# A change to a kernel

A Trainium2 kernel in Tile. Each change is traced through the code before it is run; then its result is given, and at the end why.

## The inputs

From the reference program:

~~~python
D_MODEL = 1024
BATCH = 1
SEQ = 256
DEPTH = 1
HEAD_DIM = 64
GRID_W = 64
NA_HEADS = 8
NA_WIN_ROWS = 8
NA_WIN_COLS = 16
NA_QCOL_BLOCK = 16
NA_KCOL_BLOCK = NA_QCOL_BLOCK + NA_WIN_COLS
DIL_CONFIGS = ((128, 1), (512, 4), (2048, 16))
DIL_HEADS_PER_GROUP = 4
DIL_N_GROUPS = len(DIL_CONFIGS)
DIL_QBLOCK = 64
ROT_DIM = HEAD_DIM // 4
ROPE_THETA = 500000.0
NA_WIDTH = NA_HEADS * HEAD_DIM
DIL_WIDTH = DIL_N_GROUPS * DIL_HEADS_PER_GROUP * HEAD_DIM
DIL_OUT_WIDTH = DIL_HEADS_PER_GROUP * HEAD_DIM
IN_WIDTH = 3 * NA_WIDTH + 3 * DIL_WIDTH + 2 * D_MODEL
PEER_HEADS = 8
PEER_NKEYS = 128
PEER_NEXPERTS = PEER_NKEYS * PEER_NKEYS
PEER_QDIM = 256
PEER_TOPK = 16
PEER_CHUNK = 256
PLE_DIM = 256
RMS_EPS = 1e-6
CHUNK = 64
Q_BLOCK = 128
MIX_WIDTH = D_MODEL
POOL_WIDTH = MIX_WIDTH // 2
POOL_WINDOWS = (2, 4, 8, 16)
POOL_GROUPS = len(POOL_WINDOWS)
POOL_GROUP_DIM = POOL_WIDTH // POOL_GROUPS
ATTN_WIDTH = MIX_WIDTH - POOL_WIDTH
DIFF_HEAD_DIM = 64
D_FF = 2816
EPS = 1e-6
def setup_inputs(seed=0):
    out = dict(first_inputs(seed))
    for name, value in second_inputs(seed + 1).items():
        if name != "x":
            out[name + "_2"] = value
    return out
def setup_inputs(seed=0):
    import zlib
    import numpy as np
    out = dict(_drawn_inputs(seed))
    spreads = {}
    factors = {'qk_norm_na': 3.072,
     'qk_norm_dil': 3.832,
     'norm_ple': 5.058,
     'lambda_q1_2': 2.919,
     'conv_b_2': 5.147,
     'pool_scale_2': 2.752,
     'attn_norm_g_2': 3.005,
     'norm_ffn_g_2': 3.534}
    for name, (base, spread) in spreads.items():
        noise = np.random.default_rng([zlib.crc32(name.encode()), seed]).standard_normal(out[name].shape)
        drawn = base * np.exp(spread * noise) if base else spread * noise
        out[name] = jnp.asarray(drawn.astype(out[name].dtype))
    for name, factor in factors.items():
        out[name] = (out[name] * factor).astype(out[name].dtype)
    return out
~~~

## The kernel

This version passes the check below. Parts that the changes do not touch are left out, as marked.

~~~python
from contextlib import ExitStack, contextmanager
import numpy as np
import concourse.bass as bass
import concourse.tile as tile
from concourse import mybir
from concourse._compat import with_exitstack
F32 = mybir.dt.float32
F32R = mybir.dt.float32r
F16 = mybir.dt.float16
BF = mybir.dt.bfloat16
I32 = mybir.dt.int32
U32 = mybir.dt.uint32
AF = mybir.ActivationFunctionType
OP = mybir.AluOpType
AX = mybir.AxisListType
PSUM = bass.MemoryType.PSUM
P = 128
S = 256
D = 1024
KD = D // P
EPS = 1e-6
NEG = -1.0e30
NKEY = 128
TOPK = 16
NROUTE = 48
NFIRST = 112
TAIL = 2
LJ = 1
TPLE = 3
TMIX = 3
RP = 2
PA = 2
PB = 2
PC = 0
PD = 1
PE_ = 2
PF = 1
# ... lines 38 to 41 left out
DP = 1
ROWAT = 1
DSQ = ((0, 0),)
EARLY = 4
HOOK = 3
ROW2 = 2
KORDER = (0, 2, 1, 3, 4, 6, 5, 7)
WARM = 8
QSTEP = 2
USTEP = 1
STEPS = (2, 1, 2)
WIDTH = (3, 6)
MIX_ORDER = (4, 5, 6, 0, 1, 2, 3, 7)
GSCALE = 16384.0
NPAIR = 22
G_MIX, G_FFN, G_PLE, G_MIX2, G_FFN2 = 0, 8, 16, 24, 32
QK_NA, QK_DIL, P_SCALE, A_GAIN, CONV_W, CONV_B = 40, 42, 44, 48, 52, 184
N_SMALL = 228
C_ID, C_BONE, C_INVF = 0, 128, 256
N_CONST = 257
ROW = [TOPK // (r + 1) for r in range(TOPK)]
OFF = [sum(ROW[:r]) for r in range(TOPK)]
NCAND = sum(ROW)
class HL:
    def __init__(self, hi, lo):
        self.hi, self.lo = hi, lo
    def __getitem__(self, i):
        return HL(self.hi[i], self.lo[i])
class Stream:
    def __init__(self, ctx, tc, nc, units, raw_bufs=4, part_bufs=3):
        self.tc, self.nc, self.units = tc, nc, units
        self.raw_bufs, self.ahead = raw_bufs, part_bufs - 1
        self.raw_pool = ctx.enter_context(tc.tile_pool(name="wraw", bufs=raw_bufs))
        self.part_pools = [ctx.enter_context(tc.tile_pool(name="wpart", bufs=part_bufs))]
        self.raw, self.part = {}, {}
        self.product = None
        self.loaded = self.split_to = self.used = 0
    def extend(self, ctx, bufs):
        self.part_pools.append(ctx.enter_context(self.tc.tile_pool(name="wpart2", bufs=bufs)))
        self.ahead += bufs
    def pieces(self, i, w):
        return [slice(0, w)] if i else [slice(0, w // 2), slice(w // 2, w)]
    def load(self, n):
        while self.loaded < min(n, len(self.units)):
            src = self.units[self.loaded]
            w = src.shape[1]
            r = self.raw_pool.tile([P, 1024], F32, name="wr", tag="wr")
            for c in self.pieces(self.loaded, w):
                self.nc.sync.dma_start(r[:, c], src[:, c])
            self.raw[self.loaded] = (r, w)
            self.loaded += 1
    def split(self, n):
        while self.split_to < min(n, len(self.units)):
            i = self.split_to
            self.load(i + 1)
            r, w = self.raw.pop(i)
            pool = self.part_pools[i % len(self.part_pools)]
            hi = pool.tile([P, 1024], F32R, name="wh", tag="wh")
            lo = pool.tile([P, 1024], F32R, name="wl", tag="wl")
            for c in self.pieces(i, w):
                self.last = [self.nc.scalar.activation(hi[:, c], r[:, c], AF.Copy).ins,
                             self.nc.vector.tensor_tensor(lo[:, c], r[:, c], hi[:, c].bitcast(F32), op=OP.subtract).ins]
            self.part[i] = HL(hi, lo)
            self.split_to += 1
            self.load(self.split_to + self.raw_bufs)
    @contextmanager
    def first(self):
        with ExitStack() as order:
            for e in self.last + ([] if self.product is None else [self.product]):
                order.enter_context(self.tc.issue_after(e))
            yield
    def get(self, ahead=None):
        i = self.used
        self.split(i + 1 + (self.ahead if ahead is None else ahead))
        self.used += 1
        return self.part.pop(i)
class Background:
    def __init__(self, stream):
        self.stream = stream
        self.jobs = []
        self.width = 1
    def add(self, gen):
        self.jobs.append(gen)
    def step(self, n=1):
        for _ in range(n):
            done = []
            for job in self.jobs[:self.width]:
                try:
                    with self.stream.first():
                        next(job)
                except StopIteration:
                    done.append(job)
            self.jobs = [j for j in self.jobs if j not in done]
    def drain(self):
        while self.jobs:
            self.step()
class Order:
    def __init__(self, tc, nc):
        self.tc, self.nc = tc, nc
        self.engines = [e.engine for e in (nc.tensor, nc.vector, nc.scalar)]
        self.start = self.stop = None
        self.last = {}
    def edge(self, after, before):
        info = mybir.DependencyInfo(mybir.DependencyClass.NoSync, mybir.DependencyReason.DATA)
        self.tc.add_manual_dep(after, before.name, info, reason="order")
    def in_turn(self, ins):
        for i, j in zip(ins, ins[1:]):
            self.edge(j.ins, i.ins)
    def begin(self):
        self.close()
        self.start, self.last = len(self.nc.cur_bb.bb.instructions), {}
    def end(self):
        if self.start is None:
            return
        for i in self.nc.cur_bb.bb.instructions[self.start:]:
            if i.engine in self.engines:
                if i.engine in self.last:
                    self.edge(i, self.last[i.engine])
                self.last[i.engine] = i
        self.start, self.stop = None, len(self.nc.cur_bb.bb.instructions)
    def close(self):
        if self.stop is None:
            return
        for i in self.nc.cur_bb.bb.instructions[self.stop:]:
            if i.engine in self.last and i.engine in self.engines[1:]:
                self.edge(i, self.last[i.engine])
        self.stop = None
def pause(n):
    for _ in range(n):
        yield
def run(gen):
    for _ in gen:
        pass
@with_exitstack
def block_kernel(ctx, tc, nc, a, out, dbg=None):
    TT, TS, STT, ACT = nc.vector.tensor_tensor, nc.vector.tensor_scalar, nc.vector.scalar_tensor_tensor, nc.scalar.activation
    MM = nc.tensor.matmul
    def debug(name, ap):
        if dbg is not None and name in dbg:
            nc.sync.dma_start(dbg[name], ap)
    cst = ctx.enter_context(tc.tile_pool(name="cst", bufs=1))
    keep = ctx.enter_context(tc.tile_pool(name="keep", bufs=1))
    pmm = ctx.enter_context(tc.tile_pool(name="pmm", bufs=2, space=PSUM))
    ptr = ctx.enter_context(tc.tile_pool(name="ptr", bufs=2, space=PSUM))
    def even(pool, shape, name, dtype=F32, bufs=None):
        t = pool.tile([P, 512 // (4 if dtype in (F32, U32) else 2)], dtype, name=name, **({} if bufs is None else {"bufs": bufs}))
        n = int(np.prod(shape))
        v = t[:, :n]
        if len(shape) > 1:
            v = v.rearrange("p (a b) -> p a b", a=shape[0])
        return v
    x = keep.tile([P, 2, D], F32, name="x")
    def load_x(n):
        for t in range(2):
            c = slice(n * 512, (n + 1) * 512)
            nc.sync.dma_start(x[:, t, c], a["x"][t][:, c])
    ident = cst.tile([P, P], F32, name="ident")
    nc.scalar.dma_start(ident, a["con"][:, :P])
    load_x(0)
    small = cst.tile([P, N_SMALL], F32, name="small")
    nc.scalar.dma_start(small, a["small"])
    nc.scalar.preload_act_table_set("natural_log_exp_and_others")
    eps = cst.tile([P, 1], F32, name="eps")
    nc.vector.memset(eps, EPS)
    ones = cst.tile([P, P], F32, name="ones")
    nc.vector.memset(ones, 1.0)
    p = ptr.tile([P, P], F32, name="warm", tag="mm")
    for i in range(WARM):
        nc.tensor.matmul(p, lhsT=ones, rhs=ones, start=True, stop=True)
    mhalf = cst.tile([P, 2], F32, name="mhalf")
    nc.vector.memset(mhalf, -0.5)
    identb = cst.tile([P, P], BF, name="identb")
    nc.vector.tensor_copy(identb, ident)
    sums = cst.tile([P, 8], F32, name="sums")
    cst.tile([P, 32], F32, name="room")
# ... lines 217 to 234 left out
    for g in range(NPAIR):
        units += [a["w_up"][g], a["w_up"][NPAIR + g]]
        if g > 2:
            units.append(a["w_down"][g - 3])
    units += [a["w_down"][g] for g in range(NPAIR - 3, NPAIR)]
    st = Stream(ctx, tc, nc, units, raw_bufs=4, part_bufs=3)
    st.load(1)
    load_x(1)
    st.load(4)
    bg = Background(st)
    order = Order(tc, nc)
    hT = HL(keep.tile([P, KD, S], F32R, name="h_hi"), keep.tile([P, KD, S], F32R, name="h_lo"))
    def mm3(o, l, r, start, stop):
        MM(o, lhsT=l.hi, rhs=r.hi, start=start, stop=False)
        MM(o, lhsT=l.hi, rhs=r.lo, start=False, stop=False)
        st.product = MM(o, lhsT=l.lo, rhs=r.hi, start=False, stop=stop).ins
    def split(dst, src):
        ins = ACT(dst.hi, src, AF.Copy)
        TT(dst.lo, src, dst.hi.bitcast(F32), op=OP.subtract)
        return ins
    def even_odd(ap):
        return ap.rearrange("p (t n) -> p n t", t=2)
    def in_order(ap):
        return ap.rearrange("p (n t) -> p n t", t=2)
    def rms_rstd(pool, small_pool=None):
        if small_pool is not None or isinstance(pool, type):
            own = small_pool or pool
            ss, rstd = own.tile([P, 2, 2], F32, name="ss"), own.tile([P, 2], F32, name="rstd")
        else:
            ss, rstd = even(pool, (2, 2), "ss"), even(pool, (2,), "rstd")
        for n in range(2):
            for t in range(2):
                junk = pool.tile([P, 512], BF, name=f"junk{int((n, t) in DSQ)}", bufs=1)
                c = slice(n * 512, (n + 1) * 512)
                if (n, t) in DSQ:
                    STT(junk, x[:, t, c], 1.0 / D, x[:, t, c], op0=OP.mult, op1=OP.mult, accum_out=ss[:, n, t:t + 1])
                else:
                    ACT(junk, x[:, t, c], AF.Square, scale=1.0 / 32, accum_out=ss[:, n, t:t + 1])
        STT(ss[:, 0, :], ss[:, 0, :], EPS, ss[:, 1, :], op0=OP.add, op1=OP.add)
        order.end()
        nc.gpsimd.tensor_tensor(rstd, ss[:, 0, :], mhalf, op=OP.pow)
        return rstd
    class Norm:
        def __init__(self, g0, ordered=False, second=None):
            self.g0, self.ordered, self.tiles, self.second = g0, ordered, {}, second
        def transposes(self, t, n):
            for k2 in (2 * n, 2 * n + 1):
                if k2 not in self.tiles:
                    if self.second is None and k2 >= 2:
                        p = pacc.tile([P, 512], F32, name=f"acc{2 * (k2 - 2)}")
                    else:
                        p = (ptr if k2 < 2 else self.second).tile([P, 512], F32, name="tr", tag="mm")
                    self.tiles[k2] = p.rearrange("p (j s) -> p j s", j=2)
                for j in range(2):
                    k = 2 * k2 + j
                    nc.tensor.transpose(self.tiles[k2][:, j, t * P:(t + 1) * P], x[:, t, k * P:(k + 1) * P], ident)
        def evacuate(self, n, part=slice(0, 4)):
            for k in KORDER[4 * n:4 * n + 4][part]:
                g = small[:, self.g0 + k:self.g0 + k + 1]
                src, dst = self.tiles[k // 2][:, k % 2, :], hT[:, k, :]
                if self.ordered:
                    src, dst = even_odd(src), HL(in_order(dst.hi), in_order(dst.lo))
                ACT(dst.hi, src, AF.Identity, scale=g)
                STT(dst.lo, src, g, dst.hi.bitcast(F32), op0=OP.mult, op1=OP.subtract)
        def rest(self):
            self.transposes(1, 1)
            self.evacuate(1)
    def token_row(pool, rstd, ordered=False):
        dg = pool.tile([P, 2, P], F32, name="dg", bufs=1)
        for t in range(2):
            TS(dg[:, t, :], ident, rstd[:, t:t + 1], None, op0=OP.mult)
        p = ptr.tile([P, S], F32, name="row", tag="mm")
        MM(p, lhsT=ones, rhs=dg, start=True, stop=True)
        row = pool.tile([P, S], F32, name="row", bufs=1)
        if ordered:
            ACT(in_order(row), even_odd(p), AF.Copy)
        else:
            ACT(row, p, AF.Copy)
        return row
    def rescale(pool, row, dst, bufs=2):
        for k in range(0, KD, 2):
            r = pool.tile([P, 2, S], F32, name="rsc", bufs=bufs)
            TT(r, hT.hi[:, k:k + 2, :].bitcast(F32), hT.lo[:, k:k + 2, :].bitcast(F32), op=OP.add)
            TT(r, r, row[:, None, :].to_broadcast([P, 2, S]), op=OP.mult)
            split(dst[:, k:k + 2, :], r)
            yield
    def feature_unit(o, w, rhs, half=None):
        for i, k in enumerate(KORDER):
            if i == HOOK and half is not None:
                half()
            mm3(o, w[:, k * P:(k + 1) * P], rhs[:, k, :], i == 0, i == KD - 1)
    def new_acc():
        return [pacc.tile([P, 512], F32, name=f"acc{i}") for i in range(4)]
    def token_unit(acc, w, lhs, k, first, last):
        for t in range(2):
            for n in range(2):
                mm3(acc[2 * t + n], lhs[:, k, t * P:(t + 1) * P], w[:, n * 512:(n + 1) * 512], first, last)
    def finish(acc, lhs_k, add, norm=None, tokens_first=False):
        if norm is not None:
            order.begin()
        ws = [st.get(len(lhs_k) - 1 - i) for i in range(len(lhs_k))]
        quarters = [(t, n) for t in range(2) for n in range(2)] if tokens_first else [(t, n) for n in range(2) for t in range(2)]
        for b, (t, n) in enumerate(quarters):
            for i, w in enumerate(ws):
                l, k = lhs_k[i]
                mm3(acc[2 * t + n], l[:, k, t * P:(t + 1) * P], w[:, n * 512:(n + 1) * 512], False, i == len(ws) - 1)
            add(t, n)
            if len(st.part_pools) > 1:
                st.split(st.used + max(1, b))
            elif b in (1, 3):
                st.split(st.used + b // 2 + 1)
            if norm is not None and b:
                if b == 3:
                    norm.evacuate(0, slice(EARLY, 4))
                norm.transposes(*quarters[b - 1])
                if b == 2:
                    norm.evacuate(0, slice(0, EARLY))
    def token_stage(acc, lhs, ks, add, norm, then={}, tail=None):
        tail = tail or TAIL
        for i, k in enumerate(ks[:-tail]):
            token_unit(acc, st.get(0 if i in then and not i else None), lhs, k, i == 0, False)
            if i in then:
                then[i]()
        finish(acc, [(lhs, k) for k in ks[-tail:]], add, norm)
    def add_to_x(acc):
        def add(t, n):
            c = slice(n * 512, (n + 1) * 512)
            TT(x[:, t, c], x[:, t, c], acc[2 * t + n], op=OP.add)
        return add
    with ExitStack() as ph:
        big = ph.enter_context(tc.tile_pool(name="b1", bufs=1))
        norm = Norm(G_MIX, second=ptr)
        for n in range(2):
            for t in range(2):
                if (t, n) != (1, 1):
                    norm.transposes(t, n)
            if n == 0:
                norm.evacuate(0)
        bones = big.tile([P, P], F32R, name="bones")
        rot = big.tile([P, 2, S], F32, name="rot")
        nc.sync.dma_start(rot, a["rot"])
        mask = big.tile([P, 2, 512], BF, name="mask")
        with tc.tile_pool(name="mraw", bufs=1) as nr:
            mraw = nr.tile([P, 1024], F32, name="mraw")
            nc.sync.dma_start(mraw, a["dil_mask"])
            nc.vector.tensor_copy(mask.rearrange("p a b -> p (a b)"), mraw)
            raw = nr.tile([P, P], F32, name="bones_raw")
            nc.sync.dma_start(raw, a["con"][:, C_BONE:C_BONE + P])
            ACT(bones, raw, AF.Copy)
        tiny = ph.enter_context(tc.tile_pool(name="t1", bufs=2))
        tiny.tile([P, 24], F32, name="room")
        wk = ph.enter_context(tc.tile_pool(name="w1", bufs=2))
        qkd = big.tile([P, 2, 6, S], F32, name="qkd")
        qka = big.tile([P, 2, 4, S], F32, name="qka")
        vv = big.tile([P, 2, 1280], F32, name="vv")
        gates = big.tile([P, 16, S], F32, name="gates")
        o_na = HL(big.tile([P, 4, S], F32R, name="ona_h"), big.tile([P, 4, S], F32R, name="ona_l"))
        o_dil = HL(big.tile([P, 2, S], F32R, name="odil_h"), big.tile([P, 2, S], F32R, name="odil_l"))
        banks = ExitStack()
        psc = banks.enter_context(tc.tile_pool(name="psc", bufs=2, space=PSUM))
        def head_norm(raw, sq, dst, g0, rope):
            ss = ptr.tile([P, 2, S], F32, name="tr", tag="mm")
            MM(ss, lhsT=bones, rhs=sq.hi, start=True, stop=False)
            MM(ss, lhsT=bones, rhs=sq.lo, start=False, stop=True)
            yield
            rs = wk.tile([P, 2, S], F32, name="rs")
            ACT(rs, ss, AF.Ln, scale=1.0 / 64, bias=eps)
            ACT(rs, rs, AF.Exp, scale=-0.5)
            qn = wk.tile([P, 2, S], F32, name="qn") if rope else dst
            for w in range(2):
                STT(qn[:, w, :], raw[:, w, :], small[:, g0 + w:g0 + w + 1], rs[:, w, :], op0=OP.mult, op1=OP.mult)
            yield
            if rope:
                r2 = wk.tile([P, 2, S], F32, name="r2")
                nc.vector.stream_shuffle(r2, qn, [i + 8 if i < 8 else i - 8 if i < 16 else i for i in range(32)])
                TT(qn, qn, rot[:, 0:1, :].to_broadcast([P, 2, S]), op=OP.mult)
                TT(r2, r2, rot[:, 1:2, :].to_broadcast([P, 2, S]), op=OP.mult)
                TT(dst, qn, r2, op=OP.add)
        def scores():
            return psc.tile([P, 1024], F32, name="sc")
        def dilated(cj):
            yield from pause(PA)
            both = [scores() for _ in range(2)]
            ins = []
            for qt in range(2):
                for sc in both:
                    ins.append(MM(sc[:, qt * 512:(qt + 1) * 512], lhsT=identb, rhs=mask[:, qt, :], start=True, stop=False))
            for qt in range(2):
                q = slice(qt * P, (qt + 1) * P)
                for g in range(3):
                    for h, sc in enumerate(both):
                        row = slice(64 * h, 64 * h + 64)
                        o = sc[:, qt * 512:(qt + 1) * 512]
                        o, keys = (o[:, :S], slice(0, S)) if g == 0 else (o[:, (g + 1) * P:(g + 2) * P], q)
                        ins.append(MM(o, lhsT=qkd[row, 0, 2 * g + cj, q], rhs=qkd[row, 1, 2 * g + cj, keys], start=False, stop=g == 2))
            order.in_turn(ins)
            yield
            rest = [dilated_rest(2 * cj + h, sc) for h, sc in enumerate(both)]
            for job in rest:
                bg.add(job)
                next(job)
        def dilated_rest(j, sc):
            po, cj = 64 * (j % 2), j // 2
            row = slice(po, po + 64)
            mx = tiny.tile([P, 8], F32, name="mx")
            nc.vector.tensor_reduce(mx[:, 0:2], sc.rearrange("p (a b) -> p a b", a=2), axis=AX.X, op=OP.max)
            TS(mx[:, 2:4], mx[:, 0:2], -0.125, None, op0=OP.mult)
            pr = wk.tile([P, 2, 512], F32, name="pr", tag="pr")
            for qt in range(2):
                ACT(pr[:, qt, :], sc[:, qt * 512:(qt + 1) * 512], AF.Exp, scale=0.125, bias=mx[:, 2 + qt:3 + qt], accum_out=mx[:, 4 + qt:5 + qt])
            nc.vector.reciprocal(mx[:, 6:8], mx[:, 4:6])
            for qt in range(2):
                TS(pr[:, qt, :], pr[:, qt, :], mx[:, 6 + qt:7 + qt], None, op0=OP.mult)
            yield from pause(1 + PB)
            pT = wk.tile([P, 4, S], F32, name="pT", tag="pT")
            for qt in range(2):
                p = ptr.tile([P, 4, P], F32, name="tr", tag="mm")
                for i in range(4):
                    nc.tensor.transpose(p[:, i, :], pr[:, qt, i * P:(i + 1) * P], ident)
                yield
                ACT(pT[:, :, qt * P:(qt + 1) * P], p, AF.Copy)
            yield from pause(PC)
            pv = ptr.tile([P, S], F32, name="pv", tag="mm")
            c = 512 + j * 64
            for kt in range(2):
                MM(pv[row, :], lhsT=vv[:, kt, c:c + 64], rhs=pT[:, kt, :], start=kt == 0, stop=False)
            for g in (1, 2):
                for t in range(2):
                    q = slice(t * P, (t + 1) * P)
                    MM(pv[row, q], lhsT=vv[:, t, c + g * S:c + g * S + 64], rhs=pT[:, g + 1, q], start=False, stop=g == 2 and t == 1)
            yield
            split(HL(o_dil.hi[row, cj, :], o_dil.lo[row, cj, :]), pv[row, :])
        def neighbourhood(hp):
            bias = wk.tile([P, 4, S], F32, name="pr", tag="pr")
            nc.sync.dma_start(bias, a["na_bias"][hp])
            yield
            yield from pause(PD)
            sc = scores()
            ins = []
            for qt in range(2):
                for hh in range(2):
                    i, po = 2 * hh + qt, 64 * hh
                    ins.append(MM(sc[:, i * S:(i + 1) * S], lhsT=qka[po:po + 64, 0, hp, qt * P:(qt + 1) * P],
                                  rhs=qka[po:po + 64, 1, hp, :], start=True, stop=True))
            order.in_turn(ins)
            yield
            pr = bias.rearrange("p a b -> p (a b)")
            STT(pr, sc, 0.125, pr, op0=OP.mult, op1=OP.add)
            mx = tiny.tile([P, 12], F32, name="mxn")
            nc.vector.tensor_reduce(mx[:, 0:4], pr.rearrange("p (a b) -> p a b", a=4), axis=AX.X, op=OP.max, negate=True)
            for i in range(4):
                ACT(pr[:, i * S:(i + 1) * S], pr[:, i * S:(i + 1) * S], AF.Exp, bias=mx[:, i:i + 1], accum_out=mx[:, 4 + i:5 + i])
            nc.vector.reciprocal(mx[:, 8:12], mx[:, 4:8])
            for i in range(4):
                TS(pr[:, i * S:(i + 1) * S], pr[:, i * S:(i + 1) * S], mx[:, 8 + i:9 + i], None, op0=OP.mult)
            yield from pause(1 + PE_)
            pT = wk.tile([P, 2, 2, S], F32, name="pTn", tag="pT")
            for hh in range(2):
                for qt in range(2):
                    p = ptr.tile([P, 2, P], F32, name="trn", tag="mm")
                    for kt in range(2):
                        c = (2 * hh + qt) * S + kt * P
                        nc.tensor.transpose(p[:, kt, :], pr[:, c:c + P], ident)
                    yield
                    ACT(pT[:, hh, :, qt * P:(qt + 1) * P], p, AF.Copy)
            yield from pause(PF)
            pv = ptr.tile([P, S], F32, name="pvn", tag="mm")
            for hh in range(2):
                for kt in range(2):
                    c = (2 * hp + hh) * 64
                    MM(pv[64 * hh:64 * hh + 64, :], lhsT=vv[:, kt, c:c + 64], rhs=pT[:, hh, kt, :], start=kt == 0, stop=kt == 1)
            yield
            neighbourhood.last = split(o_na[:, hp, :], pv)
        hP = mT = HL(big.tile([P, KD, S], F32R, name="hp_h"), big.tile([P, KD, S], F32R, name="hp_l"))
        for i, (c, n) in enumerate(((512, 512), (1024, 256), (0, 512))):
            ps = scores()
            per = 1024 // n
            for kk in range(KD // per):
                w = st.get(None if i or kk else 0)
                for kw in range(per):
                    k, cw = per * kk + kw, slice(kw * n, (kw + 1) * n)
                    for t in range(2):
                        mm3(ps[:, t * 512:t * 512 + n], hT[:, k, t * P:(t + 1) * P], w[:, cw], k == 0, k == 7)
                if i == 0 and kk == 0:
                    norm.rest()
                if i == 0 and kk == 1:
                    rstd = rms_rstd(wk, tiny)
            for t in range(2):
                ACT(vv[:, t, c:c + n], ps[:, t * 512:t * 512 + n], AF.Identity, scale=rstd[:, t:t + 1])
            if i == 0:
                run(rescale(wk, token_row(wk, rstd), hP))
        def heads(raw, sq, dst, g0, rope, jobs):
            yield from head_norm(raw, sq, dst, g0, rope)
            for job in jobs:
                bg.add(job)
        bg.width = WIDTH[0]
        late = ()
        for i in range(10):
            ps = pmm.tile([P, 2, S], F32, name="mm", tag="mm")
            for j in range(2):
                feature_unit(ps[:, j, :], st.get(), hP)
                if j == LJ:
                    run(late)
                bg.step(STEPS[0])
            raw = wk.tile([P, 2, S], F32, name="raw", bufs=3)
            ACT(raw, ps, AF.Copy)
            sf = wk.tile([P, 2, S], F32, name="sf")
            ACT(sf, ps, AF.Square)
            sq = HL(wk.tile([P, 2, S], F32R, name="sq_h"), wk.tile([P, 2, S], F32R, name="sq_l"))
            split(sq, sf)
            if i < 6:
                cj, g = divmod(i, 3)
                jobs = [dilated(cj)] if g == 2 else []
                late = heads(raw, sq, qkd[:, :, 2 * g + cj, :], QK_DIL, True, jobs)
            else:
                late = heads(raw, sq, qka[:, :, i - 6, :], QK_NA, False, [neighbourhood(i - 6)])
        for i in range(8):
            ps = pmm.tile([P, 2, S], F32, name="mm", tag="mm")
            for j in range(2):
                feature_unit(ps[:, j, :], st.get(), hP)
                if i == 0 and j == LJ:
                    run(late)
                bg.step(STEPS[1])
            ACT(gates[:, 2 * i:2 * i + 2, :], ps, AF.Copy)
        bg.drain()
        banks.close()
        banks = ExitStack()
        pacc = banks.enter_context(tc.tile_pool(name="pacc", bufs=1, space=PSUM))
        with tc.issue_after(neighbourhood.last.ins):
            for i in range(4):
                ACT(gates[:, i::4, :], gates[:, i::4, :], AF.Sigmoid)
        def branch(c):
            w = st.get()
            ps = pmm.tile([P, 2, S], F32, name="mm", tag="mm")
            for k in range(4):
                mm3(ps[:, 0, :], w[:, k * P:(k + 1) * P], o_na[:, k, :], k == 0, k == 3)
            for k in range(2):
                mm3(ps[:, 1, :], w[:, (4 + k) * P:(5 + k) * P], o_dil[:, k, :], k == 0, k == 1)
            m = wk.tile([P, 2, S], F32, name="mg")
            TT(m, ps, gates[:, c::8, :], op=OP.mult)
            ms = wk.tile([P, S], F32, name="ms")
            TT(ms, m[:, 0, :], m[:, 1, :], op=OP.add)
            split(mT[:, c, :], ms)
        acc = new_acc()
        for k in range(TAIL):
            branch(k)
        for k in range(KD - TAIL):
            branch(k + TAIL)
            token_unit(acc, st.get(), mT, k, k == 0, False)
        norm = Norm(G_FFN)
        finish(acc, [(mT, k) for k in range(KD - TAIL, KD)], add_to_x(acc), norm)
        debug("x1", x)
    with ExitStack() as ph:
        big = ph.enter_context(tc.tile_pool(name="b2", bufs=1))
        wk = ph.enter_context(tc.tile_pool(name="w2", bufs=2))
        G = big.tile([P, NFIRST, S], F32, name="G")
        sel = big.tile([P, S // 4, 4, 4], F16, name="sel")
        iota2 = big.tile([P, NKEY, 2], F16, name="iota2")
# ... lines 593 to 595 left out
        def scratch(n, shape=None, dtype=F32):
            v = work[:, used[0]:used[0] + n]
            used[0] += n
            if dtype != F32:
                v = v.bitcast(dtype)
            if shape is not None:
                names = "abcd"[:len(shape)]
                v = v.rearrange(f"p ({' '.join(names)}) -> p {' '.join(names)}", **dict(zip(names, shape)))
            return v
        class Scratch:
            @staticmethod
            def tile(shape, dtype, name, bufs=1):
                return scratch(int(np.prod(shape[1:])) // (2 if dtype == BF else 1), tuple(shape[1:]) if len(shape) > 2 else None, dtype)
# ... lines 609 to 617 left out
        sc = scratch(128, (8, TOPK))
# ... lines 619 to 629 left out
        def top16(src, vals, idx):
            nc.vector.max(vals[:, 0:8], src)
            nc.vector.max_index(idx[:, 0:8], vals[:, 0:8], src)
            nc.vector.match_replace(src, vals[:, 0:8], src, -3.0e38)
            nc.vector.max(vals[:, 8:16], src)
            nc.vector.max_index(idx[:, 8:16], vals[:, 8:16], src)
        def lists(i):
            for t in range(2):
                for j in range(2):
                    yield
                    top16(sS[t][:, 2 * i + j, :], vs[t][:, i, j, :], ixs[t][:, i, j, :])
        def scores(i):
            p = ptr.tile([P, 2, 2, NKEY], F32, name="trs", tag="mm")
            for t in range(2):
                for j in range(2):
                    MM(p[:, t, j, :], lhsT=qT[:, 2 * i + j, t * P:(t + 1) * P], rhs=kT[:, j, :], start=True, stop=True)
            for t in range(2):
                ACT(sS[t][:, 2 * i:2 * i + 2, :], p[:, t], AF.Identity, scale=rstd[:, t:t + 1])
            bg.add(lists(i))
        normed = ExitStack()
        hp = normed.enter_context(tc.tile_pool(name="hp", bufs=1))
        hP = HL(hp.tile([P, KD, S], F32R, name="hp_h"), hp.tile([P, KD, S], F32R, name="hp_l"))
        bg.width = 1
        for i in range(8):
            ps = pmm.tile([P, 2, S], F32, name="mm", tag="mm")
# ... lines 655 to 671 left out
        def tree(m, out):
            for n in (8, 4, 2):
                TT(m[:, :, :n], m[:, :, :n], m[:, :, n:2 * n], op=OP.add)
            TT(out, m[:, :, 0], m[:, :, 1], op=OP.add)
        def routing(t):
# ... lines 677 to 717 left out
            p = ptr.tile([P, 2, P], F16, name="tri", tag="mm")
            for i in range(2):
                nc.tensor.transpose(p[:, i, :], ids[:, i].rearrange("p k h -> p (k h)"), identh)
            pg = ptr.tile([P, P], F32, name="trr", tag="mm")
# ... lines 722 to 729 left out
        def gate_group(g, n):
            sl = slice(4 * g, 4 * g + 4)
            o = wk.tile([P, 4, 2, NKEY, 2], F16, name="onehot", tag="act")
# ... lines 733 to 737 left out
            p = ptr.tile([P, 4, NKEY], F32, name="trg", tag="mm")
# ... lines 739 to 748 left out
        def slot(i):
            return G[:, i, :] if i < NFIRST else G2[:, i - NFIRST, :]
        done = 0
        for i in range(NKEY):
            ps = pacc.tile([P, 512], F32, name=f"acc{i % 6 - 2}") if i % 6 > 1 else pmm.tile([P, 512], F32, name="mm", tag="mm")
# ... lines 754 to 762 left out
            if i == 7:
                normed.close()
                G2 = ph.enter_context(tc.tile_pool(name="G2", bufs=1)).tile([P, NKEY - NFIRST, S], F32, name="G2")
            n = 4 * done
            if n:
                ge = wk.tile([P, S], F32, name="ge")
# ... lines 769 to 781 left out
        held = []
        for i in range(NKEY):
            if i % 2 == 0:
                av = wk.tile([P, 2, 2, S], F32R, name="av", tag="act")
# ... lines 786 to 791 left out
        norm = Norm(G_PLE, second=pmm)
# ... lines 793 to 796 left out
    tab = tables.enter_context(tc.tile_pool(name="tables", bufs=1))
    trig = tab.tile([P, 2, S], F32, name="trig")
# ... lines 799 to 802 left out
    band = tab.tile([P, 4, 2, S], F32, name="band")
    pw = tab.tile([P, 4, P], F32, name="pw")
    def make_tables():
        invf = even(tab, (1,), "invf")
        nc.sync.dma_start(invf, a["con"][:, C_INVF:])
        posi = tab.tile([P, S], I32, name="posi")
        nc.sync.dma_start(posi, a["positions"].partition_broadcast(P))
        ang = tab.tile([P, S], F32, name="ang")
        nc.vector.tensor_copy(ang, posi)
        TS(ang, ang, invf, None, op0=OP.mult)
        rnd = tab.tile([P, S], F32, name="rnd")
        TS(rnd, ang, float(np.float32(1.0 / (2.0 * np.pi))), None, op0=OP.mult)
        TS(rnd, rnd, 12582912.0, None, op0=OP.add)
        TS(rnd, rnd, -12582912.0, None, op0=OP.add)
        rest = 2.0 * np.pi
# ... lines 818 to 821 left out
        wrap = tab.tile([P, S], F32, name="wrap")
# ... lines 823 to 829 left out
        lamr = tab.tile([P, 4, 64], F32, name="lamr")
# ... lines 831 to 837 left out
        cm = tab.tile([P, P], F32, name="cm")
# ... lines 839 to 844 left out
    with ExitStack() as ph:
        big = ph.enter_context(tc.tile_pool(name="b3", bufs=1))
        wk = ph.enter_context(tc.tile_pool(name="w3", bufs=2))
        pp = big.tile([P, 4, 512], F32, name="pp")
        def embed():
            praw = big.tile([P, 2, S], F32, name="praw")
            nc.sync.dma_start(praw, a["p"])
            pT = HL(big.tile([P, 2, S], F32R, name="p_h"), big.tile([P, 2, S], F32R, name="p_l"))
            split(pT, praw)
            wp = [st.get(1), st.get(1)]
            for i in range(4):
                t, n = divmod(i, 2)
                ps = pmm.tile([P, 512], F32, name="pp", tag="mm")
                for k in range(2):
                    mm3(ps, pT[:, k, t * P:(t + 1) * P], wp[k][:, n * 512:(n + 1) * 512], k == 0, k == 1)
                ACT(pp[:, i, :], ps, AF.Copy)
        acc = new_acc()
        sg = big.tile([P, 4, 512], F32, name="sg")
        rstd = None
        def begin():
            nonlocal rstd
            order.end()
            norm.rest()
            rstd = rms_rstd(wk)
            make_tables()
        def add(t, n):
            i, c = 2 * t + n, slice(n * 512, (n + 1) * 512)
            ACT(sg[:, i, :], acc[i], AF.Sigmoid, scale=rstd[:, t:t + 1])
            TT(sg[:, i, :], sg[:, i, :], pp[:, i, :], op=OP.mult)
            TT(x[:, t, c], x[:, t, c], sg[:, i, :], op=OP.add)
# ... lines 875 to 877 left out
    with ExitStack() as ph:
        big = ph.enter_context(tc.tile_pool(name="b4", bufs=1))
        wk = ph.enter_context(tc.tile_pool(name="w4", bufs=2))
        qk = big.tile([P, 2, 4, S], F32, name="qk")
        vp = big.tile([P, 2, 2, 512], F32, name="vp")
        mix = HL(big.tile([P, KD, S], F32R, name="mx_h"), big.tile([P, KD, S], F32R, name="mx_l"))
        def rope(raw, dst):
            r2 = wk.tile([P, 2, S], F32, name="r2")
            nc.vector.stream_shuffle(r2, raw, [i ^ 16 for i in range(32)])
            r1 = wk.tile([P, 2, S], F32, name="r1")
            TT(r1, raw, trig[:, 0:1, :].to_broadcast([P, 2, S]), op=OP.mult)
            TT(r2, r2, trig[:, 1:2, :].to_broadcast([P, 2, S]), op=OP.mult)
            TT(dst, r1, r2, op=OP.add)
        def differential(h):
            yield from pause(D0)
            base = psc.tile([P, 2, 512], F32, name="sc")
# ... lines 894 to 906 left out
            for qt in range(2):
# ... lines 908 to 912 left out
                pr = wk.tile([P, 2, e], F32, name=f"prd{qt}")
# ... lines 914 to 921 left out
            p = ptr.tile([P, 3, P], F32, name="tra", tag="mm")
# ... lines 923 to 926 left out
            aT = wk.tile([P, 3, P], F32, name="aT")
            ACT(aT, p, AF.Copy)
            yield from pause(1 + D2)
            po_ = ptr.tile([P, 2, P], F32, name="tro", tag="mm")
# ... lines 931 to 936 left out
            on = wk.tile([P, 2, P], F32, name="on")
# ... lines 938 to 944 left out
            p = ptr.tile([P, S], F32, name="trx", tag="mm")
# ... lines 946 to 948 left out
            of = wk.tile([P, S], F32, name="of")
            TS(even_odd(of), in_order(p), small[:, A_GAIN + h:A_GAIN + h + 1], 1.0 - lam_init, op0=OP.mult, op1=OP.mult)
            split(mix[:, 4 + h, :], of)
        def pooling(g):
            p = ptr.tile([P, S], F32, name="trp", tag="mm")
# ... lines 954 to 956 left out
            dT = wk.tile([P, S], F32, name="dT")
            ACT(dT, p, AF.Copy)
            yield from pause(1 + DP)
            p = ptr.tile([P, S], F32, name="trq", tag="mm")
            MM(p, lhsT=pw[:, g, :], rhs=dT, start=True, stop=True)
            yield
            of = wk.tile([P, S], F32, name="of")
            TS(of, p, small[:, P_SCALE + g:P_SCALE + g + 1], None, op0=OP.mult)
            split(mix[:, g, :], of)
        def token_block(then={}):
            ps = pmm.tile([P, 2, S], F32, name="mm", tag="mm")
# ... lines 968 to 981 left out
        def to_values(which, c, ps):
            for t in range(2):
                ACT(vp[:, which, t, c * S:(c + 1) * S], ps[:, t, :], AF.Identity, scale=rstd[:, t:t + 1])
        def begin2():
            nonlocal rstd
            norm2.rest()
            rstd = rms_rstd(wk)
        def rows2():
            nonlocal rstd
            row = token_row(wk, rstd, True)
            p = ptr.tile([P, 2, P], F32, name="trr", tag="mm")
            for t in range(2):
                nc.tensor.transpose(p[:, t, :], row[:, t * P:(t + 1) * P], ident)
            rstd = even(wk, (2,), "rstdn")
            nc.vector.tensor_copy(rstd, p[:, :, 0])
            TT(trig, trig, row[:, None, :].to_broadcast([P, 2, S]), op=OP.mult)
        bg.width = WIDTH[1]
# ... lines 999 to 1001 left out
        psc = banks.enter_context(tc.tile_pool(name="psc", bufs=2, space=PSUM))
# ... lines 1003 to 1005 left out
        for h in range(4):
            ps = pmm.tile([P, 2, S], F32, name="mm", tag="mm")
# ... lines 1008 to 1010 left out
            raw = wk.tile([P, 2, S], F32, name="raw", bufs=3)
# ... lines 1012 to 1023 left out
        pacc = banks.enter_context(tc.tile_pool(name="pacc", bufs=1, space=PSUM))
        debug("mix", mix.hi.bitcast(F32))
        acc = new_acc()
        norm = Norm(G_FFN2, ordered=True)
        token_stage(acc, mix, MIX_ORDER, add_to_x(acc), norm, tail=TMIX)
        debug("x4", x)
    tables.close()
    with ExitStack() as ph:
        big = ph.enter_context(tc.tile_pool(name="b5", bufs=1))
        wk = ph.enter_context(tc.tile_pool(name="w5", bufs=2))
        fg = big.tile([P, D], F32, name="fg")
        nc.sync.dma_start(fg, a["final_g"].partition_broadcast(P))
        acc = new_acc()
        def up(j, g):
            ps = (ptr if j else pmm).tile([P, 1, S], F32, name="up", tag="mm")
            first = g == 0 and j == 0
            feature_unit(ps[:, 0, :], st.get(0 if first else None), hT, norm.rest if first else None)
            return ps[:, 0, :]
        def gated(g, pair):
            ys = []
            for j, ps in enumerate(pair):
                ct = j * NPAIR + g
                taps = [small[:, CONV_W + 3 * ct + i:CONV_W + 3 * ct + i + 1] for i in range(3)]
                u = wk.tile([P, S], F32, name=f"u{j}")
                TT(u, ps, row, op=OP.mult)
                y = wk.tile([P, S], F32, name=f"y{j}")
# ... lines 1050 to 1053 left out
            sl = wk.tile([P, S], F32, name="sl")
            ACT(sl, ys[0], AF.Silu)
            sm = wk.tile([P, S], F32, name="sm")
            TT(even_odd(sm), in_order(sl), in_order(ys[1]), op=OP.mult)
            f = HL(wk.tile([P, 1, S], F32R, name="f_h", bufs=4), wk.tile([P, 1, S], F32R, name="f_l", bufs=4))
# ... lines 1059 to 1076 left out
        held = [(f, 0) for f in fs[NPAIR - TAIL:]]
        order.close()
        ss = even(big, (2, 2), "ss_out")
        rstd = even(big, (2,), "rstd_out")
        ys = [wk.tile([P, D], F32, name="yo") for _ in range(2)]
        def add(t, n):
            add_to_x(acc)(t, n)
            c = slice(n * 512, (n + 1) * 512)
            junk = wk.tile([P, 512], BF, name="junk")
            ACT(junk, x[:, t, c], AF.Square, scale=1.0 / 32, accum_out=ss[:, t, n:n + 1])
            TT(ys[t][:, c], x[:, t, c], fg[:, c], op=OP.mult)
            if n == 0:
                return
            TS(ss[:, t, 0:1], ss[:, t, 0:1], ss[:, t, 1:2], EPS, op0=OP.add, op1=OP.add)
            nc.gpsimd.tensor_tensor(rstd[:, t:t + 1], ss[:, t, 0:1], mhalf[:, 0:1], op=OP.pow)
            for i in range(2) if t else ():
                TS(ys[i][:, :512], ys[i][:, :512], rstd[:, i:i + 1], None, op0=OP.mult)
                ACT(ys[i][:, 512:], ys[i][:, 512:], AF.Identity, scale=rstd[:, i:i + 1])
                for c in (slice(0, 512), slice(512, D)):
                    nc.sync.dma_start(out[i][:, c], ys[i][:, c])
        finish(acc, held, add, tokens_first=True)
        debug("x5", x)
    banks.close()
EVEN_ODD = np.concatenate([np.arange(0, S, 2), np.arange(1, S, 2)])
ROPE = np.tile(np.concatenate([np.arange(16) + o for o in (0, 32, 16, 48)]), 2)
def _cols(w):
    k, n = w.shape
    return w.reshape(k // P, P, n // P, P).transpose(2, 1, 0, 3).reshape(n // P, P, k)
def _blocks(w, c=S):
    n, k = w.shape[1], 1024 // c
    return w.reshape(KD // k, k, P, n // c, c).transpose(3, 0, 2, 1, 4).reshape(n // c * (KD // k), P, k * c)
def _per_partition(v):
    return np.asarray(v).reshape(-1, P).T
# ... lines 1110 to 1144 left out
    row, col = np.divmod(np.arange(S), 64)
# ... lines 1146 to 1166 left out
    rot = np.zeros((P, 2, S), np.float32)
# ... lines 1168 to 1180 left out
def kernel(**inputs):
    import concourse.bacc as bacc
    from concourse.bass_utils import run_bass_kernel_spmd
    arrays = _arrays(inputs)
    nc = bacc.Bacc("TRN2", target_bir_lowering=False, num_devices=1)
    a = {n: nc.dram_tensor(f"in_{n}_dram", v.shape, mybir.dt.from_np(v.dtype), kind="ExternalInput").ap() for n, v in arrays.items()}
    out = nc.dram_tensor("out_0_dram", (2, P, D), F32, kind="ExternalOutput").ap()
    with tile.TileContext(nc) as tc:
        block_kernel(tc, nc, a, out)
    r = run_bass_kernel_spmd(nc, [{f"in_{n}_dram": v for n, v in arrays.items()}], core_ids=[0])
    return r.results[0]["out_0_dram"].transpose(1, 0, 2).reshape(1, S, D)
~~~

## The check

Each version is built for the chip and then run in the instruction-level simulator with its race detector on. The run must end, and the outputs must be finite and agree with the reference within bounds. A version can fail by a data race, a semaphore race, a deadlock, NaN or inf, wrong values, a read of memory that it has not written, or a refusal by the build. The simulator fills memory that was never written with NaN and refuses most reads of bytes that still belong to an earlier tile. Tile gives a tile its slot at its first write; tiles of one tag take their slots in the order in which the code first writes them, while other ready work may be reordered; a deadlock over slots is found when the kernel is built. The race detector takes semaphore waits and drains, with what follows from them, as order. Queue order serves between TensorE's matmuls and transposes, except in the row-tile case below; on another engine it does not order a compute instruction's write after an earlier compute instruction's read, whatever the distance. It also counts as data races, when nothing orders them, two engines on one PSUM bank and 32-partition quadrant, reads included; two matmuls from different row tiles of one tiling mode into one bank and quadrant; and two Pool instructions in which different Q7 cores both read or both write the same 16 partitions, the cores being counted from each operand's start partition. A wait on an engine's compute instruction covers its earlier compute instructions. Most reads of SBUF or PSUM bytes last written under another tensor's name are refused, padding included.

## Change 1, to the kernel above

~~~diff
--- before.py
+++ after.py
@@ -29,7 +29,7 @@
 TPLE = 3
 TMIX = 3
 RP = 2
-PA = 2
+PA = 4
 PB = 2
 PC = 0
 PD = 1
@@ -47,10 +47,11 @@
 ROW2 = 2
 KORDER = (0, 2, 1, 3, 4, 6, 5, 7)
 WARM = 8
+FILL = 5
 QSTEP = 2
 USTEP = 1
 STEPS = (2, 1, 2)
-WIDTH = (3, 6)
+WIDTH = (2, 6)
 MIX_ORDER = (4, 5, 6, 0, 1, 2, 3, 7)
 GSCALE = 16384.0
 NPAIR = 22
@@ -80,7 +81,7 @@
         self.part_pools.append(ctx.enter_context(self.tc.tile_pool(name="wpart2", bufs=bufs)))
         self.ahead += bufs
     def pieces(self, i, w):
-        return [slice(0, w)] if i else [slice(0, w // 2), slice(w // 2, w)]
+        return [slice(0, w)] if i > 1 else [slice(0, w // 2), slice(w // 2, w)]
     def load(self, n):
         while self.loaded < min(n, len(self.units)):
             src = self.units[self.loaded]
@@ -238,7 +239,7 @@
             units.append(a["w_down"][g - 3])
     units += [a["w_down"][g] for g in range(NPAIR - 3, NPAIR)]
     st = Stream(ctx, tc, nc, units, raw_bufs=4, part_bufs=3)
-    st.load(1)
+    st.load(2)
     load_x(1)
     st.load(4)
     bg = Background(st)
@@ -277,6 +278,7 @@
     class Norm:
         def __init__(self, g0, ordered=False, second=None):
             self.g0, self.ordered, self.tiles, self.second = g0, ordered, {}, second
+            self.last = {}
         def transposes(self, t, n):
             for k2 in (2 * n, 2 * n + 1):
                 if k2 not in self.tiles:
@@ -287,7 +289,7 @@
                     self.tiles[k2] = p.rearrange("p (j s) -> p j s", j=2)
                 for j in range(2):
                     k = 2 * k2 + j
-                    nc.tensor.transpose(self.tiles[k2][:, j, t * P:(t + 1) * P], x[:, t, k * P:(k + 1) * P], ident)
+                    self.last[n] = nc.tensor.transpose(self.tiles[k2][:, j, t * P:(t + 1) * P], x[:, t, k * P:(k + 1) * P], ident)
         def evacuate(self, n, part=slice(0, 4)):
             for k in KORDER[4 * n:4 * n + 4][part]:
                 g = small[:, self.g0 + k:self.g0 + k + 1]
@@ -372,13 +374,12 @@
                 norm.evacuate(0)
         bones = big.tile([P, P], F32R, name="bones")
         rot = big.tile([P, 2, S], F32, name="rot")
-        nc.sync.dma_start(rot, a["rot"])
         mask = big.tile([P, 2, 512], BF, name="mask")
-        with tc.tile_pool(name="mraw", bufs=1) as nr:
-            mraw = nr.tile([P, 1024], F32, name="mraw")
+        def constants():
+            mraw, raw = gates[:, 0:4, :].rearrange("p a b -> p (a b)"), gates[:, 4, :P]
+            nc.sync.dma_start(rot, a["rot"])
             nc.sync.dma_start(mraw, a["dil_mask"])
             nc.vector.tensor_copy(mask.rearrange("p a b -> p (a b)"), mraw)
-            raw = nr.tile([P, P], F32, name="bones_raw")
             nc.sync.dma_start(raw, a["con"][:, C_BONE:C_BONE + P])
             ACT(bones, raw, AF.Copy)
         tiny = ph.enter_context(tc.tile_pool(name="t1", bufs=2))
@@ -392,6 +393,8 @@
         o_dil = HL(big.tile([P, 2, S], F32R, name="odil_h"), big.tile([P, 2, S], F32R, name="odil_l"))
         banks = ExitStack()
         psc = banks.enter_context(tc.tile_pool(name="psc", bufs=2, space=PSUM))
+        p = psc.tile([P, 1024], F32, name="sc")
+        order.in_turn([norm.last[0]] + [nc.tensor.matmul(p[:, :P], lhsT=ones, rhs=ones, start=True, stop=True) for _ in range(FILL)])
         def head_norm(raw, sq, dst, g0, rope):
             ss = ptr.tile([P, 2, S], F32, name="tr", tag="mm")
             MM(ss, lhsT=bones, rhs=sq.hi, start=True, stop=False)
@@ -429,41 +432,38 @@
                         ins.append(MM(o, lhsT=qkd[row, 0, 2 * g + cj, q], rhs=qkd[row, 1, 2 * g + cj, keys], start=False, stop=g == 2))
             order.in_turn(ins)
             yield
-            rest = [dilated_rest(2 * cj + h, sc) for h, sc in enumerate(both)]
-            for job in rest:
-                bg.add(job)
-                next(job)
-        def dilated_rest(j, sc):
-            po, cj = 64 * (j % 2), j // 2
-            row = slice(po, po + 64)
-            mx = tiny.tile([P, 8], F32, name="mx")
-            nc.vector.tensor_reduce(mx[:, 0:2], sc.rearrange("p (a b) -> p a b", a=2), axis=AX.X, op=OP.max)
-            TS(mx[:, 2:4], mx[:, 0:2], -0.125, None, op0=OP.mult)
-            pr = wk.tile([P, 2, 512], F32, name="pr", tag="pr")
+            prs = []
+            for sc in both:
+                mx = tiny.tile([P, 8], F32, name="mx")
+                nc.vector.tensor_reduce(mx[:, 0:2], sc.rearrange("p (a b) -> p a b", a=2), axis=AX.X, op=OP.max)
+                TS(mx[:, 2:4], mx[:, 0:2], -0.125, None, op0=OP.mult)
+                pr = wk.tile([P, 2, 512], F32, name="pr", tag="pr")
+                for qt in range(2):
+                    ACT(pr[:, qt, :], sc[:, qt * 512:(qt + 1) * 512], AF.Exp, scale=0.125, bias=mx[:, 2 + qt:3 + qt], accum_out=mx[:, 4 + qt:5 + qt])
+                nc.vector.reciprocal(mx[:, 6:8], mx[:, 4:6])
+                for qt in range(2):
+                    TS(pr[:, qt, :], pr[:, qt, :], mx[:, 6 + qt:7 + qt], None, op0=OP.mult)
+                prs.append(pr)
+            yield from pause(1 + PB)
+            pTs = [wk.tile([P, 4, S], F32, name="pT", tag="pT") for _ in prs]
             for qt in range(2):
-                ACT(pr[:, qt, :], sc[:, qt * 512:(qt + 1) * 512], AF.Exp, scale=0.125, bias=mx[:, 2 + qt:3 + qt], accum_out=mx[:, 4 + qt:5 + qt])
-            nc.vector.reciprocal(mx[:, 6:8], mx[:, 4:6])
-            for qt in range(2):
-                TS(pr[:, qt, :], pr[:, qt, :], mx[:, 6 + qt:7 + qt], None, op0=OP.mult)
-            yield from pause(1 + PB)
-            pT = wk.tile([P, 4, S], F32, name="pT", tag="pT")
-            for qt in range(2):
-                p = ptr.tile([P, 4, P], F32, name="tr", tag="mm")
-                for i in range(4):
-                    nc.tensor.transpose(p[:, i, :], pr[:, qt, i * P:(i + 1) * P], ident)
+                ps = [ptr.tile([P, 4, P], F32, name="tr", tag="mm") for _ in prs]
+                for p, pr in zip(ps, prs):
+                    for i in range(4):
+                        nc.tensor.transpose(p[:, i, :], pr[:, qt, i * P:(i + 1) * P], ident)
                 yield
-                ACT(pT[:, :, qt * P:(qt + 1) * P], p, AF.Copy)
+                for p, pT in zip(ps, pTs):
+                    ACT(pT[:, :, qt * P:(qt + 1) * P], p, AF.Copy)
             yield from pause(PC)
             pv = ptr.tile([P, S], F32, name="pv", tag="mm")
-            c = 512 + j * 64
-            for kt in range(2):
-                MM(pv[row, :], lhsT=vv[:, kt, c:c + 64], rhs=pT[:, kt, :], start=kt == 0, stop=False)
-            for g in (1, 2):
-                for t in range(2):
-                    q = slice(t * P, (t + 1) * P)
-                    MM(pv[row, q], lhsT=vv[:, t, c + g * S:c + g * S + 64], rhs=pT[:, g + 1, q], start=False, stop=g == 2 and t == 1)
-            yield
-            split(HL(o_dil.hi[row, cj, :], o_dil.lo[row, cj, :]), pv[row, :])
+            ins = []
+            for i, (g, kt, q) in enumerate([(0, 0, slice(0, S)), (0, 1, slice(0, S))] + [(g, t, slice(t * P, (t + 1) * P)) for g in (1, 2) for t in range(2)]):
+                for h, pT in enumerate(pTs):
+                    c = 512 + (2 * cj + h) * 64 + g * S
+                    ins.append(MM(pv[64 * h:64 * h + 64, q], lhsT=vv[:, kt, c:c + 64], rhs=pT[:, g + 1 if g else kt, q], start=i == 0, stop=i == 5))
+            order.in_turn(ins)
+            yield
+            split(o_dil[:, cj, :], pv)
         def neighbourhood(hp):
             bias = wk.tile([P, 4, S], F32, name="pr", tag="pr")
             nc.sync.dma_start(bias, a["na_bias"][hp])
@@ -499,10 +499,12 @@
                     ACT(pT[:, hh, :, qt * P:(qt + 1) * P], p, AF.Copy)
             yield from pause(PF)
             pv = ptr.tile([P, S], F32, name="pvn", tag="mm")
-            for hh in range(2):
-                for kt in range(2):
+            ins = []
+            for kt in range(2):
+                for hh in range(2):
                     c = (2 * hp + hh) * 64
-                    MM(pv[64 * hh:64 * hh + 64, :], lhsT=vv[:, kt, c:c + 64], rhs=pT[:, hh, kt, :], start=kt == 0, stop=kt == 1)
+                    ins.append(MM(pv[64 * hh:64 * hh + 64, :], lhsT=vv[:, kt, c:c + 64], rhs=pT[:, hh, kt, :], start=kt == 0, stop=kt == 1))
+            order.in_turn(ins)
             yield
             neighbourhood.last = split(o_na[:, hp, :], pv)
         hP = mT = HL(big.tile([P, KD, S], F32R, name="hp_h"), big.tile([P, KD, S], F32R, name="hp_l"))
@@ -519,10 +521,12 @@
                     norm.rest()
                 if i == 0 and kk == 1:
                     rstd = rms_rstd(wk, tiny)
+                if i == 0 and kk == 2:
+                    constants()
+                if i == 1 and kk == 0:
+                    run(rescale(wk, token_row(wk, rstd), hP))
             for t in range(2):
                 ACT(vv[:, t, c:c + n], ps[:, t * 512:t * 512 + n], AF.Identity, scale=rstd[:, t:t + 1])
-            if i == 0:
-                run(rescale(wk, token_row(wk, rstd), hP))
         def heads(raw, sq, dst, g0, rope, jobs):
             yield from head_norm(raw, sq, dst, g0, rope)
             for job in jobs:
~~~

### Trace

1. Hunks in diff order:
 - `PA` goes from 2 to 4, `FILL = 5` is new, and `WIDTH[0]` goes from 3 to 2. These set background timing only.
 - `pieces` halves units 0 and 1. `st.load(2)` now precedes `load_x(1)`.
 - `Norm.last` keeps the last transpose for each n.
 - The `mraw` pool is removed. `constants()` stages the mask and bones in `gates[:, 0:4, :]` and `gates[:, 4, :P]`, and also loads `rot`.
 - Five fill matmuls write one `psc` tile "sc", chained after `norm.last[0]`.
 - `dilated` and `dilated_rest` are merged. One job now holds two sc, two pr and two pT tiles, plus two `ptr` tiles at once. Both heads share one `pv`.
 - The `neighbourhood` PV matmuls are interleaved over hh and ordered.
 - `constants()` is called at i=0, kk=2. `rescale` moves to i=1, kk=0.

2. Does `pieces` agree between its two users? `load` and `split` both call it with the unit index, so unit 1 is loaded and split as 0:512 and 512:1024. `self.last` holds the second piece's pair. The halves cover the tile.

3. Norm and fill. The first loop runs transposes (0,0), (1,0) and (0,1), so `norm.last[0]` exists and is the (1,0) one. The fill writes `p[:, :128]`, fp32 ones by ones, into PSUM with start and stop set. That is legal, as in the warm-up. Nothing reads the tile, so its slot frees after the fifth matmul. PSUM holds pmm 2, ptr 2 and psc 2×2 = 8 banks, unchanged.

4. `constants()`. Is `gates` bound when it runs? It is created before the value loop, and the call is at kk=2 of 0..3 (n=512, per=2). `mraw` covers 4×256 = 1024 columns, all written by DMA before `tensor_copy` reads them. `raw` is 128 columns, written before `ACT(bones, raw, AF.Copy)`. The first uses of `bones`, `rot` and `mask` are in `head_norm` at i=1 of the head loop and in `dilated`, both later. The gate loop later overwrites all 16 rows of `gates` under the same name, and Tile tracks the write after read. This closes.

5. Moved `rescale`. The i=0 `ACT(vv...)` uses `rstd` from kk=1. At i=1, kk=0, `token_row` takes a `ptr` tile. `hP` is first read in the head loop, after all of this. `hT` is only read. Nothing is missing.

6. New PV chain. For each h, items i=0..5 are kt 0 and 1 over all 256 columns, then (g,t) halves. `start` is set only at i=0, on rows 64h..64h+63. Those are quadrants 0-1 for h=0 and 2-3 for h=1. The Trainium skill's PSUM page says `first_mm` clears the bank only over the quadrants written, so the other head's start does not clear this head's bits. All 128 rows of `pv` are written before `split(o_dil[:, cj, :], pv)`. `HL.__getitem__` passes the tuple on. The contraction uses all 128 rows, so there are no row tiles. The same holds for the neighbourhood interleave.

7. Slots of the merged job: can its tiles all be had? Count `next` calls in `dilated`:
 - n1-n4: pause(4).
 - n5: score matmuls.
 - n6: softmax, writing pr0 and pr1.
 - n7, n8: pause.
 - n9: qt=0 transposes into ps0 and ps1.
 - n10: pT copies, then qt=1 transposes.
 - n11: copies and PV.
 - n12: split.

 Four background steps run per unit i. dilated(0) is added at i=3, j=1: n1,n2 there, n3,n4 at i=4 j=0, n5,n6 at i=4 j=1, n7,n8 at i=5 j=0, n9,n10 at i=5 j=1, and n11,n12 at i=6 j=0. It runs alone with two pr, two pT and two ptr slots. n10's ptr tiles wait only for the copies of n9's tiles. This job is served.

8. dilated(1), called d1, is added by `run(late)` at i=6, j=1: n1,n2 there and n3,n4 at i=7 j=0. At i=7, j=1 `run(late)` runs the heads of i=6 and adds neighbourhood(0), called nb0. The job list is [d1, nb0] and width 2 admits both. `bg.step(2)` then emits:
 - d1 n5: scores into both sc slots.
 - nb0 n1: `bias = wk.tile(..., tag="pr")` and its `dma_start`.
 - d1 n6: pr0, then pr1, both tag "pr".
 - nb0 n2: pause.

 So the first-write order in tag "pr" is nb0.bias, d1.pr0, d1.pr1. `wk` has bufs=2. d0's pr tiles have had their last reads, so bias and pr0 take the two slots. pr1 needs one of them released.

9. Can nb0.bias be released first? Its last reads are nb0's transposes `nc.tensor.transpose(p[:, kt, :], pr[:, c:c + P], ident)` at nb0 n7-n10. Its scores can run: nb0.sc (n3) takes d1.sc0's slot once pr0's Exp has read it. Its softmax can run too. The transposes need `ptr` tiles of tag "mm". Code order after that: (d1 n7, nb0 n3), (d1 n8, nb0 n4) at i=8 j=0; (d1 n9, nb0 n5), (d1 n10, nb0 n6) at i=8 j=1; (d1 n11, nb0 n7), ... at i=9 j=0. In that tag d1's ps0 and ps1 of n9, and those of n10, are first written before nb0's "trn" tiles. The first write of ps1 is a transpose reading pr1.

10. Cycle: pr1's Exp waits for the slot of bias. The release of bias waits for nb0's transposes. Those tiles are first written after d1's ps1. ps1's transpose reads pr1.

11. Could pr0 release its slot instead? pr0 is also read at n10 (qt=1) into a third ptr tile, again first written after ps1. So pr0's release also waits on pr1. Both exits are shut. Reordering other ready work does not help, because first writes of one tag keep the code's order.

12. Would the old timing have met this? With PA=2 the pr tiles of d1 were written at its n4, at i=7 j=0, before nb0 existed, so bias came after them. PA=4 moves n6 behind the bias DMA. The count in step 8 rests on STEPS[0]=2 and LJ=1, both printed.

13. Weighing. The data paths of steps 2-6 close. The slot cycle of steps 8-11 follows from the printed emission order, depends on no timing, and would be met during the build's scheduling, before any simulated value. The forecast is a deadlock over the two "pr" slots, crossed with the `ptr` tag order.

Verdict before the run: it deadlocks (chance of passing: 4 in 100).

### Result

The version deadlocked.

~~~text
DeadlockException: Deadlock detected!
Tile pr_1200 (needed by I-1201, InstActivation from kernel.py::442) is waiting for a slot of tag 'pr' (without tag= or offset=, a tile's tag is its name) of pool 'w1' (bufs=2); all of that tag's slots are held by pr_1186, pr_1191.
Tile wh_2126 (needed by I-2128, InstActivation from kernel.py::103) is waiting for a slot of tag 'wh' (without tag= or offset=, a tile's tag is its name) of pool 'wpart' (bufs=3); all of that tag's slots are held by wh_1979, wh_2026, wh_2095.
Tile wr_2130 (needed by I-2131, InstDMACopy from kernel.py::91) is waiting for a slot of tag 'wr' (without tag= or offset=, a tile's tag is its name) of pool 'wraw' (bufs=4); all of that tag's slots are held by wr_1945, wr_1983, wr_2030, wr_2099.
If the tiles on a line above must be live at the same time, raise bufs= for their tag or give some of them another tag.
  line 1192, in kernel: with tile.TileContext(nc) as tc:
~~~

## Trying a fix

Steps 8 to 11 already found this fault: pr_1200 is the second head's `pr` of `dilated(1)`, while pr_1186 (`bias` of `neighbourhood(0)`) and pr_1191 (the first head's `pr`) hold both slots. `PA = 4` set the order; the `wh` and `wr` lines are likely the stalled weight stream.

~~~diff
--- before.py
+++ after.py
@@ -30,5 +30,5 @@
 TMIX = 3
 RP = 2
-PA = 4
+PA = 3
 PB = 2
 PC = 0
~~~

With `PA = 3`, `dilated(1)` writes both `pr` tiles at its fifth `next`, in the same round as `neighbourhood(0)`'s first but ahead of it. `bias` then waits only for transposes whose `ptr` tiles come earlier. The new risk is that a `head_norm` tile now falls between ps0, ps1 and their copies; those copies do not depend on it. A fault hidden behind the deadlock, such as a race, remains the larger doubt. Chance of passing: 83 in 100.

The patched version passed the check.

The pass confirms that no slot deadlock, race or wrong value remains for the check, with the `head_norm` tile that the forecast feared in place; the patched version was not run on a chip. The patch cures the fault and adds no edge. It gives up one of the two rounds that the change added to the pause before the dilated scores. The order still rests on the counts that `PA`, `STEPS` and `LJ` give and, within that round, on the job list, in which `dilated(1)` stands ahead of `neighbourhood(0)`.

## Why change 1 failed

The rule is stated under The check: tiles of one tag are first written in the order in which the code writes them, and a tile that finds no free slot waits for a release. If that release needs the waiting tile itself, the build has no order to offer.

Before the change, `PA = 2` protected these lines: the dilated softmax wrote its `pr` tiles before `neighbourhood(0)` had joined the jobs, so `bias` came after them in the tag.

On a chip. The build stops while the instructions are being ordered, so no program exists and nothing reaches a chip.

The trace in hindsight. Step 1 is wrong to put `FILL` among values that set background timing only: it sets the number of fill matmuls, which step 3 then treats rightly. Step 8 decided the forecast, by counting `next` calls, and steps 9 to 11 closed both releases. The counts hold when recounted: 12 `next` calls in the merged job at `PA = 4` and four background steps per unit. Step 12's account of the old timing also holds, with the `pr` tiles at n4, i=7, j=0. The data paths closed in steps 2 to 6 stand in the patched version too. The deciding steps rested on no left-out lines.

To carry over. When jobs that interleave share a slot tag and one of them must hold several of the tag's slots at once, count the generator steps to see whether another job's first write falls before or between its tiles. Then check whether each holder's release needs the tile still waiting, through the order of other tags too.
